# Hybrid layer of attention, gated recurrence and a gated embedding output

A Trainium2 kernel in Tile, and a series of changes to it. Each change is traced through the code, then its result is given.

The kernel computes projections, an eight-head attention, a four-head gated recurrence, up-projections and a gated embedding product for 512 positions of width 1024. Products that need precision split each fp32 operand into a float32r high part and a remainder, and `mm3` sums three of the four partial products in PSUM. The tensor engine is scheduled by hand in the order in which the code is written: Python generators such as `attention` and `recurrence` are resumed by `tick` against a modelled clock, so their matmuls fall between those of the projections. Attention runs 24 steps, where `scores` writes a probability tile and `transposed` reads it, in this version through the copy that `divide` makes, `LAG` steps later, and `out_values` closes each pair of heads. SBUF tiles share slots by tag with the counts in `BUFS`, PSUM has eight banks under the tags `mm`, `g` and `a`, and Tile orders all accesses by its dependency tracking.

## The inputs

The reference program's inputs, by name, type and shape:

~~~text
x: float32 [1, 512, 1024]
p: float32 [1, 1, 512, 256]
norm_gain: float32 [1, 1024]
w_in: float32 [1, 1024, 6144]
q_norm_gain: float32 [1, 64]
k_norm_gain: float32 [1, 64]
rel_bias: float32 [32, 8]
hgrn_lb_logits: float32 [1, 512]
hgrn_out_gain: float32 [1, 512]
w_up_a: float32 [1, 512, 1024]
w_up_b: float32 [1, 512, 1024]
w_out: float32 [1, 1024, 1024]
w_ple: float32 [1, 256, 1024]
w_ple_gate: float32 [1, 1024, 1024]
~~~

## The kernel

This version passes the check below. Parts that the changes do not touch are left out, as marked.

~~~python
import math
from contextlib import ExitStack
import numpy as np
import concourse.bass as bass
import concourse.tile as tile
from concourse import mybir
from concourse._compat import with_exitstack
from concourse.masks import make_identity
F32 = mybir.dt.float32
R = mybir.dt.float32r
I32 = mybir.dt.int32
AF = mybir.ActivationFunctionType
OP = mybir.AluOpType
AX = mybir.AxisListType
S = 512
D = 1024
KD = D // 128
NT = S // 128
HEADS = 8
HPAIRS = 4
GH = 4
PLE = 256
EPS = 1e-6
NEG = -1e30
STEPS4 = (2, 8)
STEPS = ((0, 1), (2,), (3,))
HP = 3.1
AP = 6.4
LAG = 3
H0 = 8.0
XN = 3.0
RT = 8.0
LD = 2
WARM = 8
ONPOOL = (2, 4, 6)
ORDER = [("bg", 0), ("ag", 0), ("bf", 1), ("bg", 1), ("ag", 1), ("gb", 0), ("bf", 2), ("gb", 1), ("gb", 2), ("bg", 2), ("ag", 2),
         ("gb", 3), ("bf", 3), ("gb", 4), ("gb", 5), ("bg", 3), ("ag", 3), ("ga", 0), ("ga", 1), ("gb", 6), ("gb", 7),
         ("ga", 4), ("ga", 2), ("ga", 3), ("ga", 5), ("ga", 6), ("ga", 7)] + [("ub", i) for i in range(KD)]
PAIRS = (0, 4, 1, 5, 2, 6, 3, 7)
HALF = S // 2
AHEAD = 150
ENG = {mybir.EngineType.PE}
FIRST = {mybir.EngineType.Activation, mybir.EngineType.DVE, mybir.EngineType.SP}
NSMALL = 18
@with_exitstack
def hybrid_layer_kernel(
    ctx: ExitStack,
    tc: tile.TileContext,
    xT: bass.AP,
    pT: bass.AP,
    smalls: bass.AP,
    brow: bass.AP,
    masks: bass.AP,
    w_tok: bass.AP,
    w_tr: bass.AP,
    w_up: bass.AP,
    w_o: bass.AP,
    w_g: bass.AP,
    w_p: bass.AP,
    out: bass.AP,
):
    nc = tc.nc
    V, A, G, PE = nc.vector, nc.scalar, nc.gpsimd, nc.tensor
    cst = ctx.enter_context(tc.tile_pool(name="cst", bufs=1))
    sb = ctx.enter_context(tc.tile_pool(name="sb", bufs=1))
    psum = ctx.enter_context(tc.tile_pool(name="psum", bufs=1, space=bass.MemoryType.PSUM))
    ctx.enter_context(tc.manual_schedule(engines=ENG))
    BUFS = {"w": 2, "wh": 3, "wl": 3, "A": 16, "R": 4, "X": 16, "YB": 8, "H": 10, "T": 3, "Q": 4, "QM": 2, "QX": 2, "KT": 2, "P": 2, "PC": 2, "PT": 2,
            "PT0": 2, "PT2": 2, "SG": 4, "YS": 1, "VV": 8, "s32": 1, "st": 1, "ps": 8}
    def unit(tag, name, dt=F32, shape=(128, 512)):
        return sb.tile(list(shape), dt, tag=tag, bufs=BUFS[tag], name=name)
    def bank(tag, name):
        return psum.tile([128, 512], F32, tag=tag, bufs={"mm": 4, "g": 2, "a": 2}[tag], name=name)
    now = [0.0]
    sides = []
    done = set()
    def spawn(gen, after=0.0):
        sides.append([now[0] + after, gen])
    def run_due():
        again = True
        while again:
            again = False
            for s_ in list(sides):
                w = s_[0]
                if callable(w):
                    if not w():
                        continue
                elif w > now[0]:
                    continue
                again = True
                try:
                    y = next(s_[1])
                    s_[0] = y if callable(y) else now[0] + y
                except StopIteration:
                    sides.remove(s_)
    def tick(us):
        now[0] += us
        run_due()
    def cost(us):
        now[0] += us
    sm = cst.tile([128, NSMALL], F32, name="sm")
    with tc.high_priority():
        nc.scalar.dma_start(sm, smalls)
    A.preload_act_table_set("natural_log_exp_and_others")
    mkf = cst.tile([128, 32 + 32 * 7], F32, name="mkf")
    xr = []
    def load_x(k0, k1):
        for k in range(k0, k1):
            t = unit("H", f"xr{k}")
            nc.sync.dma_start(t, xT[:, k, :])
            xr.append(t)
    warm = bank("g", "warm")
    one = nc.const_aps.tensor(1.0, (128, 128), F32)
    for i in range(WARM):
        PE.matmul(warm[:, 0:128], one, one, start=True, stop=True)
    epsc = cst.tile([128, 1], F32, name="epsc")
    V.memset(epsc, EPS)
    onec = cst.tile([128, 1], F32, name="onec")
    V.memset(onec, 1.0)
    identf = unit("YS", "identf")
    make_identity(nc, identf[:, 0:128])
    identr = cst.tile([128, 128], R, name="identr")
    G.tensor_copy(identr, identf[:, 0:128])
    ident = identr.bitcast(F32)
    sc = cst.tile([128, NT, 128], F32, name="sc")
    G.memset(sc, 0.0)
    gain = sm[:, 0:8]
    kgain = sm[:, 9:10]
    ogain = sm[:, 10:14]
    lbl = sm[:, 14:18]
    eye = mkf[:, 0:32]
    mk = mkf[:, 32:].bitcast(I32).rearrange("p (l t) -> p l t", l=7)
    qgain = cst.tile([128, 1], F32, name="qgain")
    lb = cst.tile([128, 6, GH], F32, name="lb")
    lbv, ln1mlb = lb[:, 3], lb[:, 5]
    def lower_bound():
        V.tensor_scalar(qgain, sm[:, 8:9], 0.125, None, op0=OP.mult)
        V.tensor_copy(lb[:, 0], lbl)
        V.tensor_sub(lb[:, 1], lbl, lb[:, 0])
        A.activation(lb[:, 1], lb[:, 1], AF.Exp)
        V.reciprocal(lb[:, 2], lb[:, 1])
        V.tensor_mul(lb[:, 2], lb[:, 1], lb[:, 2])
        V.tensor_sub(lb[:, 3], lb[:, 2], lb[:, 2])
        V.tensor_scalar(lb[:, 4], lb[:, 3], -1.0, 1.0, op0=OP.mult, op1=OP.add)
        A.activation(lb[:, 5], lb[:, 4], AF.Ln)
    pinned = {}
    def pin(op, engine="V"):
        if engine in pinned:
            tc.add_manual_dep(op.ins, pinned[engine].name,
                              mybir.DependencyInfo(mybir.DependencyClass.NoSync, mybir.DependencyReason.DATA))
        pinned[engine] = op.ins
    def split(hi, lo, src):
        A.activation(hi, src, AF.Copy)
        V.tensor_tensor(lo, src, hi.bitcast(F32), op=OP.subtract)
    def scale_split(hi, lo, src, g):
        A.activation(hi, src, AF.Copy, scale=g)
        V.scalar_tensor_tensor(lo, src, g, hi.bitcast(F32), op0=OP.mult, op1=OP.subtract)
    wseq, wraw, wtile, wpos = [], [], [], [0]
    def w_sequence():
        for g in (2, 3, None, 0, 1):
            if g is None:
                wseq.extend([(w_tr[0], KD, 128), (w_tr[4], KD, 128)])
            else:
                wseq.extend((w_tok[g, kp], 2, 512) for kp in range(4))
        for kind, i in ORDER:
            if kind == "bf":
                wseq.extend([(w_tr[i], KD, 128), (w_tr[4 + i], KD, 128)])
            elif kind == "ub":
                wseq.append((w_up[i, 1], 4, 128))
            else:
                wseq.append((w_tr[{"bg": 12, "ag": 8, "ga": 16, "gb": 24}[kind] + i], KD, 128))
        for n in range(KD):
# ... lines 173 to 176 left out
    def w_load(upto):
        while len(wraw) <= min(upto, len(wseq) - 1):
            ap, kn, cols = wseq[len(wraw)]
            raw = unit("w", f"wf{len(wraw)}", shape=(128, kn, cols))
            nc.sync.dma_start(raw, ap)
            wraw.append(raw)
    def w_split(upto):
        while len(wtile) <= min(upto, len(wseq) - 1):
            i = len(wtile)
            w_load(i)
            ap, kn, cols = wseq[i]
            hi = unit("wh", f"wh{i}", R, (128, kn, cols))
            lo = unit("wl", f"wl{i}", R, (128, kn, cols))
            with tc.high_priority(offset=AHEAD):
                A.activation(hi, wraw[i], AF.Copy)
                pin(V.tensor_tensor(lo, wraw[i], hi.bitcast(F32), op=OP.subtract))
            wtile.append((hi, lo))
    def weight(ap, ahead=LD):
        i = wpos[0]
        wpos[0] += 1
        assert wseq[i][0] is ap or str(wseq[i][0]) == str(ap), i
        w_load(i + ahead)
        w_split(i + ahead)
        return wtile[i]
    def mm3(ps, wh, wl, xh, xl, kn, us=0.227):
        n, tot = 0, 3 * kn
        for k in range(kn):
            for a, b in ((wh, xh), (wh, xl), (wl, xh)):
                PE.matmul(ps, a[:, k, :], b[k], start=(n == 0), stop=(n == tot - 1))
                n += 1
            tick(3 * us)
    def sigmoid(dst, src):
        A.activation(dst, src, AF.Exp, scale=-1.0)
        A.activation(dst, dst, AF.Ln, bias=onec[:, 0:1])
        A.activation(dst, dst, AF.Exp, scale=-1.0)
    def rsqrt(y, t, ms):
        A.activation(t, ms, AF.Ln, bias=epsc[0:t.shape[0], 0:1])
        A.activation(y, t, AF.Exp, scale=-0.5)
        V.scalar_tensor_tensor(t, ms, EPS, y, op0=OP.add, op1=OP.mult)
        V.tensor_tensor(t, t, y, op=OP.mult)
        V.tensor_scalar(t, t, -0.5, 1.5, op0=OP.mult, op1=OP.add)
        V.tensor_tensor(y, y, t, op=OP.mult)
# ... lines 219 to 231 left out
    rt = cst.tile([128, NT], F32, name="rt")
    n16 = [cst.tile([128, 16], F32, name=f"n16{c}") for c in "syt"]
    def x_gain(k0, k1):
        for k in range(k0, k1):
            h_ = unit("A", f"gh{k}", R)
            l_ = unit("A", f"gl{k}", R)
            scale_split(h_, l_, xr[k], gain[:, k:k + 1])
            gh.append(h_)
            gl.append(l_)
    def w_halves(i):
        hi = unit("wh", f"wh{i}", R, (128, 2, 512))
        lo = unit("wl", f"wl{i}", R, (128, 2, 512))
        wtile.append((hi, lo))
        for kk in range(2):
            if i == 0 and kk == 0:
                V.tensor_copy(hi[:, kk], wraw[i][:, kk])
                yield
                V.tensor_tensor(lo[:, kk], wraw[i][:, kk], hi[:, kk].bitcast(F32), op=OP.subtract)
            else:
                split(hi[:, kk], lo[:, kk], wraw[i][:, kk])
            yield
    ssum = unit("YB", "ssum")
    def x_square(k):
        if k == 0:
            A.activation(ssum, xr[0], AF.Square)
            return
        t = unit("YB", f"xsq{k}")
        A.activation(t, xr[k], AF.Square)
        V.tensor_tensor(ssum, ssum, t, op=OP.add)
    def column_norms(src, n, name, tag):
# ... lines 262 to 275 left out
        V.transpose(z, u)
        return y, z
    def x_norm():
        with tc.high_priority(offset=AHEAD):
            y, rstd = column_norms(ssum, D, "xn", "YB")
            for g in range(4):
                V.tensor_copy(rt[32 * g:32 * g + 32], y[0:32].rearrange("p (t g) -> p t g", g=4)[:, :, g])
            x_normalise(rstd)
        yield RT
        for t in range(NT):
            A.activation(vb[t], vb[t], AF.Copy, scale=rt[:, t:t + 1])
    def x_normalise(rstd):
        with tc.manual_schedule(engines={mybir.EngineType.DVE}):
            def scaled(k):
                if k < KD and k not in ONPOOL:
                    V.scalar_tensor_tensor(xr[k], xr[k], gain[:, k:k + 1], rstd, op0=OP.mult, op1=OP.mult)
# ... lines 292 to 305 left out
    def proj_tr(i, name):
        ws = weight(w_tr[i])
        ps = bank("mm", name)
        mm3(ps, ws[0], ws[1], xh, xl, KD)
        return ps
# ... lines 311 to 327 left out
    def values(banks, name, scale=None):
        v = []
        for t in range(NT):
            v.append(unit("VV", f"{name}v{t}"))
            A.activation(v[t], banks[t], AF.Copy, scale=1.0 if scale is None else scale[:, t:t + 1])
        return v
    def silu_block(i, name):
        ps = proj_tr(i, name)
        t = unit("SG", name + "s")
        sigmoid(t, ps)
        V.tensor_tensor(t, t, ps, op=OP.mult)
        done.add(name)
        return t
# ... lines 341 to 364 left out
    def hgrn_intra(h):
# ... lines 366 to 370 left out
            def v(t, half):
                return t.rearrange("p (n two b) -> p n two b", two=2, b=b)[:, :, half, :]
# ... lines 373 to 381 left out
        def near():
            c2 = cum.rearrange("p (g n two) -> p g n two", n=16, two=2)
            o = qm[:, :, 32:48]
            pin(V.tensor_tensor(o, c2[:, :, :, 1], c2[:, :, :, 0], op=OP.subtract))
            A.activation(o, o, AF.Exp)
            V.tensor_tensor(o, q.rearrange("p g (n two) -> p g n two", two=2)[:, :, :, 1], o, op=OP.mult)
        def fours(b):
            kx = unit("Q", f"hkx{h}_{b}")
            qx = unit("QX", f"hqx{h}_{b}", shape=(128, 16, 48))
            n, m = S // (4 * b), 8 // b
            parts = [(d, 4 - d, e * b) for d, e in ((1, 0), (2, 3), (3, 5))]
            k4 = kx.rearrange("p (n f t) -> p n f t", f=4, t=b)
            c4 = cum.rearrange("p (n f t) -> p n f t", f=4, t=b)
            b4 = kb.rearrange("p (n f t) -> p n f t", f=4, t=b)
            q4 = q.rearrange("p g (m f t) -> p g m (f t)", m=m, f=4)
            x4 = qx.rearrange("p g (m e) -> p (g m) e", m=m)
            y4 = qx.rearrange("p g (m e) -> p g m e", m=m)
            G.memset(k4[:, :, 3, :], 0.0)
            def end(w):
                return c4[:, :, 0:w, b - 1:b].to_broadcast([128, n, w, b])
            pin(V.tensor_tensor(k4[:, :, 0:3], end(3), c4[:, :, 0:3], op=OP.subtract))
            for d, w, e in parts:
# ... lines 404 to 408 left out
            for d, w, e in parts:
                o = y4[:, :, :, e:e + w * b]
                V.tensor_tensor(o, q4[:, :, :, d * b:4 * b], o, op=OP.mult)
            return kx, qx
        s32 = unit("s32", f"s32{h}", shape=(128, NT, 32))
        def pred(li, out, src):
            V.copy_predicated(out(s32), out(mk[:, li, None, :].to_broadcast([128, NT, 32])), src)
        xs = {}
        for b in (64, 32):
            xs[b] = halves(b)
            yield HP
        for b in STEPS4:
            xs[b] = fours(b)
            yield 1.75 * HP
        near()
        yield HP
        kd = unit("KT", f"hkd{h}", shape=(128, 3 * 128))
        cv = cum.rearrange("p (c t) -> p c t", c=NT)
        k3 = kd.rearrange("p (c t) -> p c t", c=3)
        pin(V.tensor_tensor(k3, cv[:, 0:3, 127:128].to_broadcast([128, 3, 128]), cv[:, 0:3, :], op=OP.subtract))
        A.activation(kd, kd, AF.Exp)
        V.tensor_tensor(kd, kd, kb[:, :3 * 128], op=OP.mult)
        yield 2.5
        lpb = bank("g", f"lpb{h}")
        lpa = bank("g", f"lpa{h}")
# ... lines 434 to 437 left out
        for c in range(NT):
            for half in range(2):
                o, i = c * 128, 64 * (c % 2) + 32 * half
                PE.matmul(big[i:i + 32, c // 2, :], xs[64][:, o + 32 * half:o + 32 * half + 32],
                          xs[64][:, o + 64:o + 128], start=True, stop=True)
        for c in range(NT):
            for half in range(2):
                o, i = c * 128 + 64 * half, 64 * (c % 2) + 32 * half
                PE.matmul(big[i:i + 32, 2 + c // 2, 0:32], xs[32][:, o:o + 32], xs[32][:, o + 32:o + 64],
                          start=True, stop=True)
        tiles = [(c, g, slice(32 * g, 32 * g + 32), c * 128 + 32 * g) for c in range(NT) for g in range(4)]
        for b in (8, 2):
            kx, qx = xs[b]
            for c, g, p_, o in tiles:
                PE.matmul(l4[b][p_, c, :], kx[:, o:o + 32], qx[:, 4 * c + g, :], start=True, stop=True)
        for c, g, p_, o in tiles:
            PE.matmul(lnr[p_, c, :], kb[:, o:o + 32], qm[:, 4 * c + g, :], start=True, stop=True)
        cost(1.5)
        A.activation(cum, cum, AF.Exp)
        with tc.high_priority(offset=AHEAD):
# ... lines 458 to 476 left out
    def hgrn_out(h, vb):
        kb, qm, cum, kd = hg[h][:4]
        nk = 3 * 128
        yield 5.0
        kt = bank("g", f"hktp{h}")
        for c in range(3):
            PE.transpose(kt[:, c * 128:c * 128 + 128], kd[:, c * 128:c * 128 + 128], ident)
        cost(0.33)
        kts = unit("KT", f"hkt{h}", shape=(128, 3 * 128))
        A.activation(kts[:, :nk], kt[:, :nk], AF.Copy)
        yield 2.5
        hv = slice(h * 128, h * 128 + 128)
        dsp = bank("g", f"hds{h}")
        for c in range(3):
            PE.matmul(dsp[:, c * 128:c * 128 + 128], kts[:, c * 128:c * 128 + 128], vb[c][:, hv],
                      start=True, stop=True)
        cost(0.65)
        st = unit("st", f"st{h}", shape=(128, 3, 128))
        V.tensor_copy(st[:, 0], dsp[:, 0:128])
        for c in (1, 2):
            e = c * 128 + 127
            V.scalar_tensor_tensor(st[:, c], st[:, c - 1], cum[:, e:e + 1], dsp[:, c * 128:c * 128 + 128],
                                   op0=OP.mult, op1=OP.add)
        yield 3.0
        op_ = bank("g", f"hop{h}")
        for c in range(NT):
            s_ = slice(c * 128, c * 128 + 128)
            PE.matmul(op_[:, s_], vb[c][:, hv], sc[:, c, :], start=True, stop=(c == 0))
            if c:
                PE.matmul(op_[:, s_].rearrange("p (g t) -> p g t", t=32), st[:, c - 1], qm[:, 4 * c:4 * c + 4, 0:32],
                          start=False, stop=True)
        cost(1.5)
        o = unit("YB", f"ho{h}")
        t = unit("Q", f"ht{h}")
        with tc.high_priority(offset=AHEAD):
# ... lines 512 to 515 left out
    def hgrn_gated(h, sbg, res):
        yield lambda: f"bg{h}" in done and (h == 0 or f"yb{h - 1}" in done)
        sb_, o = sbg[h], hg[h][4]
        V.tensor_tensor(sb_, sb_, o, op=OP.mult)
        h_ = unit("YB", f"ybh{h}", R)
        l_ = unit("YB", f"ybl{h}", R)
        split(h_, l_, sb_)
        res.append((h_, l_))
        done.add(f"yb{h}")
    def recurrence(vb, sbg, res):
        for h in range(GH):
            yield lambda: h in hg
            if h == 0:
                yield H0
            yield from hgrn_intra(h)
            yield from hgrn_out(h, vb)
            spawn(hgrn_gated(h, sbg, res))
            yield HP
    def qk_norm(name, banks, g, res):
        raws = []
        ss = cst.tile([128, NT, HEADS], F32, name=name + "ss")
        y = cst.tile([128, NT, HEADS], F32, name=name + "y")
        t_ = cst.tile([128, NT, HEADS], F32, name=name + "t")
        for t in range(NT):
            raw = unit(("P", "PC")[t % 2] if name == "q" else "R", f"{name}r{t}")
            A.activation(raw, banks[t], AF.Copy)
            sq = unit("PT", f"{name}q{t}")
            A.activation(sq, raw, AF.Square)
            V.tensor_reduce(ss[:, t], sq.rearrange("p (h d) -> p h d", h=HEADS), axis=AX.X, op=OP.add)
            raws.append(raw)
        V.tensor_scalar(ss, ss, 1.0 / 64, None, op0=OP.mult)
        rsqrt(y, t_, ss)
        for t in range(NT):
            r3 = raws[t].rearrange("p (h d) -> p h d", h=HEADS)
            V.tensor_tensor(r3, r3, y[:, t, :, None].to_broadcast([128, HEADS, 64]), op=OP.mult)
        yield 14.0
        if name == "q":
            yield from stacked_queries(raws, g, res)
        else:
            res.extend(raws)
        done.add(name)
    def stacked_queries(raws, g, res):
        for i in range(HPAIRS):
            tp = bank("a", f"qtp{i}")
            for t in range(NT):
                PE.transpose(tp[:, t * 128:t * 128 + 128], raws[t][:, i * 128:i * 128 + 128], ident)
            cost(0.44)
            with tc.high_priority(offset=AHEAD):
                for j in range(2):
                    qs = unit("A", f"qs{2 * i + j}", R)
                    own, other = slice(64 * j, 64 * j + 64), slice(64 - 64 * j, 128 - 64 * j)
                    A.activation(qs[own], tp[own], AF.Copy, scale=g[own])
                    V.scalar_tensor_tensor(qs[other], tp[own], g[own], qs[own].bitcast(F32),
                                           op0=OP.mult, op1=OP.subtract)
                    res.append(qs)
            yield 1.5
    def doubled_keys(raws, i):
        tp = bank("a", f"ktp{i}")
        for t in range(NT):
            PE.transpose(tp[:, t * 128:t * 128 + 128], raws[t][:, i * 128:i * 128 + 128], ident)
        cost(0.44)
        res = []
        for j in range(2):
            kh = unit("A", f"kh{2 * i + j}", R)
            kl = unit("A", f"kl{2 * i + j}", R)
            own, other = slice(64 * j, 64 * j + 64), slice(64 - 64 * j, 128 - 64 * j)
            with tc.high_priority(offset=AHEAD):
                scale_split(kh[own], kl[own], tp[own], kgain[own])
            for k_ in (kh, kl):
                nc.sync.dma_start(k_[other].bitcast(F32), k_[own].bitcast(F32))
            res.append((kh, kl))
        return res
    def attention(qn, kraw, va, sags, res):
        kn, scaled = [], []
        def blocks(qbs):
            return [(qb, sum(128 * (b + 1) for b in qbs[:i]), 128 * (qb + 1)) for i, qb in enumerate(qbs)]
        def scores(h, qbs, T):
            sp = bank("a", f"s{h}{qbs[0]}")
            for qb, o, nk in blocks(qbs):
                qs = slice(qb * 128, qb * 128 + 128)
                for i, k_ in enumerate(kn[h]):
                    PE.matmul(sp[:, o:o + nk], qn[h][:, qs], k_[:, :nk], start=(i == 0), stop=(i == 1))
                cost(2 * (nk + 32) / 2400)
            with tc.high_priority(offset=AHEAD):
                pr = unit("P", f"p{h}{qbs[0]}")
                for qb, o, nk in blocks(qbs):
                    p_ = pr[:, o:o + nk]
                    st = unit("ps", f"ps{h}{qb}", shape=(128, 16))
                    V.tensor_tensor_reduce(p_, sp[:, o:o + nk], T[:, nk - 1::-1], -1.0, 3e38,
                                           OP.add, OP.min, st[:, 0:1])
                    A.activation(p_, p_, AF.Exp, bias=st[:, 0:1], scale=-1.0, accum_out=st[:, 1:2])
                    scaled.append((p_, st))
            return pr
        def divide(n):
            if n not in prs:
                return
            with tc.high_priority(offset=AHEAD):
                for _, st in scaled:
                    pin(V.reciprocal(st[:, 2:3], st[:, 1:2]))
                for p_, st in scaled:
                    A.activation(p_, p_, AF.Copy, scale=st[:, 2:3])
                h, i = steps[n]
                w = 128 * sum(qb + 1 for qb in STEPS[i])
                c = unit("PC", f"pc{h}{i}", R)
                nc.scalar.dma_start(c[:, 0:w].bitcast(F32), prs[n][:, 0:w])
                prs[n] = c
            scaled.clear()
        def transposed(h, qbs, pr):
            n = sum(qb + 1 for qb in qbs)
            tp = bank("a", f"pt{h}{qbs[0]}")
            for kb in range(n):
                PE.transpose(tp[:, kb * 128:kb * 128 + 128].bitcast(R), pr[:, kb * 128:kb * 128 + 128], identr)
            cost(0.06 * n)
            pt = unit("PT" if n == NT else f"PT{qbs[0]}", f"ptS{h}{qbs[0]}", shape=(128, n * 128))
            with tc.high_priority(offset=AHEAD):
                A.activation(pt, tp[:, :n * 128], AF.Copy)
            return pt
        def out_values(hp, pts):
            o = bank("mm", f"o{hp}")
            for i, qbs in enumerate(STEPS):
                for qb, o0, nk in blocks(qbs):
                    qs = slice(qb * 128, qb * 128 + 128)
                    for kb in range(qb + 1):
                        for j in range(2):
                            h0 = hp * 128 + 64 * j
                            PE.matmul(o[64 * j:64 * j + 64, qs], va[kb][:, h0:h0 + 64],
                                      pts[2 * hp + j, i][:, o0 + kb * 128:o0 + kb * 128 + 128],
                                      start=(kb == 0), stop=(kb == qb))
            cost(2.5)
            ya = unit("YS", f"ya{hp}")
            V.tensor_tensor(ya, o, sags[hp], op=OP.mult)
            h_ = unit("A", f"yah{hp}", R)
            l_ = unit("A", f"yal{hp}", R)
            split(h_, l_, ya)
            res.append((h_, l_))
            done.add(f"ya{hp}")
        def bias(h):
            t = unit("T", f"bias{h}")
            if h < 2:
                V.tensor_copy(t[:, 0:1], kraw[NT - 1][:, 0:1])
            row = brow[h:h + 1, :]
            nc.sync.dma_start(t, bass.AP(tensor=row.tensor, offset=row.offset, ap=[[1, 128], [1, 512]]))
            return t
        while not {"q", "k"} <= done:
            yield lambda: {"q", "k"} <= done
        T = {0: bias(0), 1: bias(1)}
        kn += doubled_keys(kraw, 0)
        yield 7.0
        NS = len(STEPS)
        steps = [(h, i) for h in range(HEADS) for i in range(NS)]
        prs, pts = {}, {}
        pending = None
        for n in range(len(steps) + LAG + 1):
            if pending is not None:
                while f"ag{pending}" not in done:
                    yield lambda: f"ag{pending}" in done
                out_values(pending, pts)
                pending = None
            if LAG <= n < len(steps) + LAG:
                h, i = steps[n - LAG]
                pts[h, i] = transposed(h, STEPS[i], prs.pop(n - LAG))
                if i == NS - 1 and h % 2:
                    pending = h // 2
            divide(n - 1)
            if n < len(steps):
                h, i = steps[n]
                prs[n] = scores(h, STEPS[i], T[h])
                if i == 1 and h + 2 < HEADS:
                    T[h + 2] = bias(h + 2)
                if i == 1 and h % 2 and h + 1 < HEADS:
                    yield 1.0
                    kn += doubled_keys(kraw, h // 2 + 1)
                yield AP * (1.0 if n >= LAG else 0.8)
            else:
                yield AP * 0.5
    def drain(name):
        while name not in done:
            tick(0.5)
    def start(kp):
        if kp == 0:
            h_ = unit("A", "gh0", R)
            l_ = unit("A", "gl0", R)
            gh.append(h_)
            gl.append(l_)
            w0, w1 = w_halves(0), w_halves(1)
            next(w0)
            scale_split(h_[:, 0:256], l_[:, 0:256], xr[0][:, 0:256], gain[:, 0:1])
            next(w0)
            scale_split(h_[:, 256:512], l_[:, 256:512], xr[0][:, 256:512], gain[:, 0:1])
            t = unit("H", "xr3")
            V.memset(t[:, 0:1], 0.0)
            nc.sync.dma_start(t, xT[:, 3, :])
            xr.append(t)
# ... lines 709 to 725 left out
        elif kp == 2:
# ... lines 727 to 731 left out
            x_square(5)
        else:
            x_square(6)
            x_square(7)
# ... lines 736 to 742 left out
    sb.tile([128, 48], F32, tag="step", bufs=1, name="step")
# ... lines 744 to 747 left out
    def head(i):
        f_ = proj_tr(i, f"bf{i}")
        q_ = proj_tr(4 + i, f"bq{i}")
        with tc.high_priority(offset=AHEAD):
            hgrn_gates(i, f_, q_)
    head(0)
    spawn(qk_norm("q", proj_tok(0, "aq", xh, xl), qgain[:, 0:1], qn))
    spawn(qk_norm("k", proj_tok(1, "ak", xh, xl), kgain, kn))
    spawn(attention(qn, kn, va, sags, ya))
    def up(i, n, ys, name):
        ws = weight(w_up[n, i])
        ps = bank("mm", name)
        mm3(ps, ws[0], ws[1], [y[0] for y in ys], [y[1] for y in ys], 4)
        return ps
    sg = {}
    for kind, i in ORDER:
        if kind == "bf":
            head(i)
        elif kind == "bg":
            sbgs.append(silu_block(12 + i, f"bg{i}"))
        elif kind == "ag":
            sags.append(silu_block(8 + i, f"ag{i}"))
        elif kind == "ub":
            drain(f"yb{GH - 1}")
            ps = up(1, i, yb, f"ub{i}")
            V.tensor_tensor(sg["gb", i], ps, sg["gb", i], op=OP.mult)
        else:
            ps = proj_tr({"ga": 16, "gb": 24}[kind] + i, f"{kind}{i}")
            sg[kind, i] = unit("H" if kind == "gb" else "A" if i < 4 else "R", f"s{kind}{i}")
            sigmoid(sg[kind, i], ps)
    mh, ml = [], []
    for n in range(KD):
        ga, gb = sg["ga", n], sg["gb", n]
        drain(f"ya{HPAIRS - 1}")
        ps = up(0, n, ya, f"ua{n}")
        h_ = unit("YB", f"mh{n}", R)
        l_ = unit("A", f"ml{n}", R)
        with tc.high_priority(offset=AHEAD):
            V.tensor_tensor(ga, ps, ga, op=OP.mult)
            V.tensor_tensor(ga, ga, gb, op=OP.add)
            split(h_, l_, ga)
        mh.append(h_)
        ml.append(l_)
    left, right, lo4, hi4 = slice(0, HALF), slice(HALF, S), slice(0, 4), slice(4, 8)
    def arith(dst, a, b, op):
        pin(V.tensor_tensor(dst, a, b, op=op))
    def add(dst, a, b):
        arith(dst, a, b, OP.add)
    def sub(dst, a, b):
        arith(dst, a, b, OP.subtract)
    def act(dst, src, f=AF.Copy, scale=1.0):
        pin(A.activation(dst, src, f, scale=scale), "A")
    high = act
    def low(h_, l_, src):
        sub(l_, src, h_.bitcast(F32))
    def load(dst, src):
        pin(nc.sync.dma_start(dst, src), "S")
    store = iter(["VV"] * 8 + ["SG"] * 4 + ["P", "PC"] * 2 + ["QM"] * 2 + ["QX"] * 2 + ["R"] * 4)
    hf = [None] * KD
    t12 = [None] * 4
    B = {i: [None] * 4 for i in ("11", "21", "22", "t1", "t2", "t3", "t4")}
    def first_half_terms(k):
        if k < 3:
            tag = ("KT", "PT0", "PT2")[k]
            h_, l_ = (unit(tag, f"b11{c}{k}", R, (128, HALF)) for c in "hl")
        else:
            both = unit("YS", "b11", R)
            h_, l_ = both[:, left], both[:, right]
        high(h_, hf[k][:, left])
        t12[k] = unit("H", f"ta{k}")
        sub(t12[k][:, left], hf[k][:, left], hf[k][:, right])
        low(h_, l_, hf[k][:, left])
        B["11"][k] = (h_, l_)
    def second_half_terms(k):
        top, bot, a = hf[k], hf[k + 4], t12[k]
        b = unit("H", f"tb{k}")
        terms = []
        for src, name, ij in ((a, "ta", ("t1", "t2")), (b, "tb", ("t3", "t4")), (bot, "hh", ("21", "22"))):
            h_, l_ = (unit(next(store), name + c, R) for c in "hl")
            terms.append((h_, l_, src))
            for i, half in zip(ij, (left, right)):
# ... lines 829 to 837 left out
    class Quadrants:
        def __init__(self, p):
            self.p, self.w, self.s = p, {}, {}
        def first(self):
            self.r0 = unit("w", f"gr{self.p}", shape=(128, KD, 128))
            load(self.r0, w_g[self.p])
            return self
        def second(self):
            p = self.p
            if p:
                self.r21, self.r22 = (unit("A", f"gr{c}{p}", shape=(128, 4, 128)) for c in "ab")
                load(self.r21, w_g[p + 4][:, lo4])
                load(self.r22, w_g[p + 4][:, hi4])
            else:
                r1 = unit("w", f"gs{p}", shape=(128, KD, 128))
                load(r1, w_g[p + 4])
                self.r21, self.r22 = r1[:, lo4], r1[:, hi4]
            self.s["22"] = self.r22
            return self
        def sums(self, *names):
            for c in names:
# ... lines 859 to 867 left out
                elif c == "s2":
                    add(dst, self.s["s1"], self.r0[:, lo4])
                else:
                    add(dst, self.s["s2"], self.r0[:, hi4])
        def highs(self, *names):
            for c in names:
                if c == "r0":
                    self.w[c] = (unit("wh", f"gwh{self.p}", R, (128, KD, 128)), unit("wl", f"gwl{self.p}", R, (128, KD, 128)))
                    self.s[c] = self.r0
                else:
                    self.w[c] = tuple(unit("X", f"{c}{e}{self.p}", R, (128, 4, 128)) for e in "hl")
                high(self.w[c][0], self.s[c])
        def lows(self, *names):
            for c in names:
                low(self.w[c][0], self.w[c][1], self.s[c])
        def __getitem__(self, c):
            if c in self.w:
                return self.w[c]
            part = {"11": lo4, "12": hi4}[c]
            return [t[:, part] for t in self.w["r0"]]
    class Embedding:
        def __init__(self, p):
            self.raw = unit("T", f"pw{p}", shape=(128, 2, 2, 128))
            self.halves = [unit("A", f"pw{c}{p}", R, (128, 2, 2, 128)) for c in "hl"]
            load(self.raw, w_p[p])
        def high(self):
            high(self.halves[0], self.raw)
        def low(self):
            low(*self.halves, self.raw)
    ph, pl, pws = [], [], []
    for at, n in enumerate(PAIRS):
# ... lines 899 to 901 left out
        if at == 5:
            W = Quadrants(0).first().second()
# ... lines 904 to 918 left out
        if n < 4:
            first_half_terms(n)
        else:
            second_half_terms(n - 4)
        if at in (2, 3):
# ... lines 924 to 935 left out
    for p in range(4):
        pes = [bank("ag"[p % 2], f"pe{p}{i}") for i in range(2)]
        a, b, c, d = (bank("mm", f"g{i}{p}") for i in "abcd")
        uv, s0, s1 = (unit("YB", f"{i}{p}") for i in ("uv", "sa", "sb"))
        u, v = uv[:, left], uv[:, right]
        last = p == 3
        thirdW = Quadrants(p + 2).first().second() if p < 2 else None
        if p < 2:
            pws.append(Embedding(p + 2))
        def embed(i, *parts):
            h_, l_ = pws[p].halves
            for k in range(2):
                for cols in parts or ((slice(0, S),), (left, right))[k]:
                    for n, (wt, t) in enumerate(((h_, ph), (h_, pl), (l_, ph))):
                        PE.matmul(pes[i][:, cols], wt[:, i, k, :], t[k][:, cols], start=k == n == 0,
                                  stop=k == 1 and n == 2 and (bool(parts) or cols == right))
            tick(1.36 if not parts else 0.68)
        def product(dst, i, j, begin=True):
            n = 0
            for k in range(4):
                bh, bl = B[j][k]
                for wt, bt in ((W[i][0], bh), (W[i][0], bl), (W[i][1], bh)):
                    PE.matmul(dst[:, left], wt[:, k, :], bt, start=begin and n == 0, stop=n == 11, skip_group_check=not begin)
                    n += 1
            tick(1.36)
        def gate(s, sign, cols):
            act(s[:, cols], s[:, cols], AF.Sigmoid, sign)
        def gated(s, i, cols=slice(0, S), p=p, pes=pes):
            arith(s[:, cols], s[:, cols], pes[i][:, cols], OP.mult)
            add(s[:, cols], s[:, cols], hf[p + 4 * i][:, cols])
            load(out[p + 4 * i][:, cols], s[:, cols])
        def first_of_1(u=u, d=d, s1=s1):
            add(s1[:, left], u, d[:, left])
            gate(s1, -1.0, left)
        def first_of_0():
            product(a, "12", "21", False)
            act(s0[:, left], a[:, left], AF.Sigmoid)
        def second_of_0():
            product(c, "s4", "22", False)
            add(s0[:, right], u, c[:, left])
            gate(s0, 1.0, right)
        def second_of_1():
            add(s1[:, right], v, d[:, left])
            gate(s1, -1.0, right)
        def prepare(what, *names):
            if not last:
                getattr(nextW, what)(*names)
# ... lines 983 to 1046 left out
def _blocks(w, kn):
    n = w.shape[1] // 128
    return w.reshape(kn, 128, n, 128).transpose(2, 1, 0, 3)
def _bucket(n):
    if n < 16:
        return n
    return min(31, 16 + int(math.log(n / 16) / math.log(128) * 16))
def kernel(**inputs):
# ... lines 1055 to 1077 left out
    mk[:, 0, :] = _np.tile((keys % 2 == 0) & (queries == keys + 1), (4, 1))
    for i, b in enumerate(STEPS4):
        for d in (1, 2, 3):
            m = (keys // (4 * b) == queries // (4 * b)) & (queries // b - keys // b == d)
            mk[:, 1 + 3 * i + d - 1, :] = _np.tile(m, (4, 1))
    eye = _np.tile(_np.eye(32, dtype=_np.float32), (4, 1))
# ... lines 1084 to 1094 left out
    for name, a in ins:
        a = _np.ascontiguousarray(a)
        arrays[f"in_{name}_dram"] = a
        args.append(nc.dram_tensor(f"in_{name}_dram", a.shape, _mybir.dt.from_np(a.dtype), kind="ExternalInput").ap())
    args.append(nc.dram_tensor("out_0_dram", (KD, 128, S), F32, kind="ExternalOutput").ap())
# ... lines 1100 to 1105 left out
~~~

## The check

Each version is built for the chip and then run in the instruction-level simulator with its race detector on. The run must end, and the outputs must be finite and agree with the reference within bounds. A version can fail by a data race (a PSUM bank conflict among them), a semaphore race, a deadlock, NaN or inf, wrong values, a read of memory that it has not written, or a refusal by the build. The simulator fills memory that was never written with NaN and refuses most reads of bytes that still belong to an earlier tile. Tile gives a tile its slot at its first write; tiles of one tag take their slots in the order in which the code first writes them, while other ready work may be reordered; a deadlock over slots is found when the kernel is built.

## Change 1, to the kernel above

~~~diff
--- before.py
+++ after.py
@@ -25,8 +25,8 @@
 STEPS4 = (2, 8)
 STEPS = ((0, 1), (2,), (3,))
 HP = 3.1
-AP = 6.4
-LAG = 3
+AP = 6.1
+LAG = 2
 H0 = 8.0
 XN = 3.0
 RT = 8.0
@@ -65,7 +65,7 @@
     sb = ctx.enter_context(tc.tile_pool(name="sb", bufs=1))
     psum = ctx.enter_context(tc.tile_pool(name="psum", bufs=1, space=bass.MemoryType.PSUM))
     ctx.enter_context(tc.manual_schedule(engines=ENG))
-    BUFS = {"w": 2, "wh": 3, "wl": 3, "A": 16, "R": 4, "X": 16, "YB": 8, "H": 10, "T": 3, "Q": 4, "QM": 2, "QX": 2, "KT": 2, "P": 2, "PC": 2, "PT": 2,
+    BUFS = {"w": 2, "wh": 3, "wl": 3, "A": 16, "R": 4, "X": 16, "YB": 8, "H": 10, "T": 3, "Q": 4, "QM": 2, "QX": 2, "KT": 2, "P": 4, "PT": 2,
             "PT0": 2, "PT2": 2, "SG": 4, "YS": 1, "VV": 8, "s32": 1, "st": 1, "ps": 8}
     def unit(tag, name, dt=F32, shape=(128, 512)):
         return sb.tile(list(shape), dt, tag=tag, bufs=BUFS[tag], name=name)
@@ -537,7 +537,7 @@
         y = cst.tile([128, NT, HEADS], F32, name=name + "y")
         t_ = cst.tile([128, NT, HEADS], F32, name=name + "t")
         for t in range(NT):
-            raw = unit(("P", "PC")[t % 2] if name == "q" else "R", f"{name}r{t}")
+            raw = unit("P" if name == "q" else "R", f"{name}r{t}")
             A.activation(raw, banks[t], AF.Copy)
             sq = unit("PT", f"{name}q{t}")
             A.activation(sq, raw, AF.Square)
@@ -606,26 +606,19 @@
                     A.activation(p_, p_, AF.Exp, bias=st[:, 0:1], scale=-1.0, accum_out=st[:, 1:2])
                     scaled.append((p_, st))
             return pr
-        def divide(n):
-            if n not in prs:
-                return
+        def divide():
             with tc.high_priority(offset=AHEAD):
                 for _, st in scaled:
                     pin(V.reciprocal(st[:, 2:3], st[:, 1:2]))
                 for p_, st in scaled:
                     A.activation(p_, p_, AF.Copy, scale=st[:, 2:3])
-                h, i = steps[n]
-                w = 128 * sum(qb + 1 for qb in STEPS[i])
-                c = unit("PC", f"pc{h}{i}", R)
-                nc.scalar.dma_start(c[:, 0:w].bitcast(F32), prs[n][:, 0:w])
-                prs[n] = c
             scaled.clear()
         def transposed(h, qbs, pr):
             n = sum(qb + 1 for qb in qbs)
             tp = bank("a", f"pt{h}{qbs[0]}")
             for kb in range(n):
-                PE.transpose(tp[:, kb * 128:kb * 128 + 128].bitcast(R), pr[:, kb * 128:kb * 128 + 128], identr)
-            cost(0.06 * n)
+                PE.transpose(tp[:, kb * 128:kb * 128 + 128], pr[:, kb * 128:kb * 128 + 128], ident)
+            cost(0.11 * n)
             pt = unit("PT" if n == NT else f"PT{qbs[0]}", f"ptS{h}{qbs[0]}", shape=(128, n * 128))
             with tc.high_priority(offset=AHEAD):
                 A.activation(pt, tp[:, :n * 128], AF.Copy)
@@ -666,6 +659,7 @@
         prs, pts = {}, {}
         pending = None
         for n in range(len(steps) + LAG + 1):
+            divide()
             if pending is not None:
                 while f"ag{pending}" not in done:
                     yield lambda: f"ag{pending}" in done
@@ -676,7 +670,7 @@
                 pts[h, i] = transposed(h, STEPS[i], prs.pop(n - LAG))
                 if i == NS - 1 and h % 2:
                     pending = h // 2
-            divide(n - 1)
+                yield AP * 0.4
             if n < len(steps):
                 h, i = steps[n]
                 prs[n] = scores(h, STEPS[i], T[h])
@@ -685,9 +679,7 @@
                 if i == 1 and h % 2 and h + 1 < HEADS:
                     yield 1.0
                     kn += doubled_keys(kraw, h // 2 + 1)
-                yield AP * (1.0 if n >= LAG else 0.8)
-            else:
-                yield AP * 0.5
+            yield AP * (0.6 if n >= LAG else 0.8)
     def drain(name):
         while name not in done:
             tick(0.5)
@@ -802,7 +794,7 @@
         sub(l_, src, h_.bitcast(F32))
     def load(dst, src):
         pin(nc.sync.dma_start(dst, src), "S")
-    store = iter(["VV"] * 8 + ["SG"] * 4 + ["P", "PC"] * 2 + ["QM"] * 2 + ["QX"] * 2 + ["R"] * 4)
+    store = iter(["VV"] * 8 + ["SG"] * 4 + ["P"] * 4 + ["QM"] * 2 + ["QX"] * 2 + ["R"] * 4)
     hf = [None] * KD
     t12 = [None] * 4
     B = {i: [None] * 4 for i in ("11", "21", "22", "t1", "t2", "t3", "t4")}
~~~

The change drops the DMA copy of the probabilities into `PC`, gives `P` four slots, sets `LAG` to 2, calls `divide()` at the top of each attention step, and transposes in fp32 with `ident`. Two things are to be checked: whether `divide` has scaled every tile that `transposed` reads, and whether the four `P` slots cover the live `raw` and `pr` tiles in order.

`scores` appends each `(p_, st)` pair to `scaled`. `divide()` comes first in every step, scales every pair in the list and ends with `scaled.clear()`. Step n thus divides what step n - 1 wrote, while `prs.pop(n - LAG)` hands `transposed` the tile of step n - 2, divided one step before. The loop has 24 + 2 + 1 = 27 steps: the last tile is written at step 23, divided at 24 and transposed at 25, and `out_values` follows at 26. The transposes read 384 or 512 columns, exactly what `blocks` lays out, and `pr`, `tp` and `ident` are all accessed as fp32.

Tag `P` first serves four `raw` tiles, one per slot. `done.add("q")` stands after the last transpose of `stacked_queries`, and attention waits for it, so every reader of a `raw` tile precedes the first `pr`. Later, the `pr` of step n follows the tile of step n - 4, whose transposes were written in step n - 2. At most steps n - 2, n - 1 and n are live: three of four slots.

Verdict: it passes the check.

Result: the version passed the check.

## Change 2, on top of change 1

~~~diff
--- before.py
+++ after.py
@@ -65,7 +65,7 @@
     sb = ctx.enter_context(tc.tile_pool(name="sb", bufs=1))
     psum = ctx.enter_context(tc.tile_pool(name="psum", bufs=1, space=bass.MemoryType.PSUM))
     ctx.enter_context(tc.manual_schedule(engines=ENG))
-    BUFS = {"w": 2, "wh": 3, "wl": 3, "A": 16, "R": 4, "X": 16, "YB": 8, "H": 10, "T": 3, "Q": 4, "QM": 2, "QX": 2, "KT": 2, "P": 4, "PT": 2,
+    BUFS = {"w": 2, "wh": 3, "wl": 3, "A": 16, "R": 4, "X": 16, "YB": 8, "H": 10, "T": 3, "Q": 4, "QM": 2, "QX": 2, "KT": 2, "P": 4, "PC": 1, "PT": 2,
             "PT0": 2, "PT2": 2, "SG": 4, "YS": 1, "VV": 8, "s32": 1, "st": 1, "ps": 8}
     def unit(tag, name, dt=F32, shape=(128, 512)):
         return sb.tile(list(shape), dt, tag=tag, bufs=BUFS[tag], name=name)
@@ -117,10 +117,10 @@
     V.memset(epsc, EPS)
     onec = cst.tile([128, 1], F32, name="onec")
     V.memset(onec, 1.0)
-    identf = unit("YS", "identf")
-    make_identity(nc, identf[:, 0:128])
     identr = cst.tile([128, 128], R, name="identr")
-    G.tensor_copy(identr, identf[:, 0:128])
+    idf = unit("YS", "idf")
+    make_identity(nc, idf[:, 0:128])
+    V.tensor_copy(identr, idf[:, 0:128])
     ident = identr.bitcast(F32)
     sc = cst.tile([128, NT, 128], F32, name="sc")
     G.memset(sc, 0.0)
@@ -613,11 +613,15 @@
                 for p_, st in scaled:
                     A.activation(p_, p_, AF.Copy, scale=st[:, 2:3])
             scaled.clear()
+        def copied(pr):
+            c = unit("PC", f"pc{h}{i}", R)
+            nc.scalar.dma_start(c.bitcast(F32), pr)
+            return c
         def transposed(h, qbs, pr):
             n = sum(qb + 1 for qb in qbs)
             tp = bank("a", f"pt{h}{qbs[0]}")
             for kb in range(n):
-                PE.transpose(tp[:, kb * 128:kb * 128 + 128], pr[:, kb * 128:kb * 128 + 128], ident)
+                PE.transpose(tp[:, kb * 128:kb * 128 + 128].bitcast(R), pr[:, kb * 128:kb * 128 + 128], identr)
             cost(0.11 * n)
             pt = unit("PT" if n == NT else f"PT{qbs[0]}", f"ptS{h}{qbs[0]}", shape=(128, n * 128))
             with tc.high_priority(offset=AHEAD):
@@ -667,7 +671,7 @@
                 pending = None
             if LAG <= n < len(steps) + LAG:
                 h, i = steps[n - LAG]
-                pts[h, i] = transposed(h, STEPS[i], prs.pop(n - LAG))
+                pts[h, i] = transposed(h, STEPS[i], copied(prs.pop(n - LAG)))
                 if i == NS - 1 and h % 2:
                     pending = h // 2
                 yield AP * 0.4
~~~

The change copies each probability tile by DMA into a one-slot `PC` tile before transposing it as float32r with `identr`, and builds `identr` on the vector engine from `idf`. Two things are to be checked: whether the transposes release the single `PC` slot before the next copy needs it, and whether every column of `pr` that the DMA in `copied` reads was written by `scores`.

Each `c` in tag `PC` is written by one DMA and read by the three or four transposes of the same call to `transposed`. The next `copied` stands in the following step, after those transposes, so its DMA waits only for work already written. None of that work needs the new `c`, so one slot suffices.

For `STEPS[0] = (0, 1)`, `blocks` yields offset 0 with 128 keys and offset 128 with 256 keys. `V.tensor_tensor_reduce` thus writes columns 0 to 384 of `p00`, and 384 to 512 get no write. `unit("P", ...)` has 512 columns, and `nc.scalar.dma_start(c.bitcast(F32), pr)` reads them all. Tag `P` has four slots, all used before by the query tiles, so `p00` takes a slot that held one of them. Each query tile was written over all 512 columns, so the last 128 columns still belong to that earlier tile when the first copy reads them. The simulator refuses that read.

On a chip the stale columns would only be carried into `c`: `transposed` reads `n * 128`, here 384, columns.

Verdict: it reads memory that it has not written, or goes out of bounds.

Result: the version read memory that it had not written, or went out of bounds.

~~~text
RuntimeError: Attempt to read data for sbuf tensor p00_1366 (id: 216) accessed memory that's potentially conflicting with
  - qr0_802 (line 71, id: 142)
~~~

## Change 3, on top of change 1

~~~diff
--- before.py
+++ after.py
@@ -25,8 +25,8 @@
 STEPS4 = (2, 8)
 STEPS = ((0, 1), (2,), (3,))
 HP = 3.1
-AP = 6.1
-LAG = 2
+AP = 6.4
+LAG = 3
 H0 = 8.0
 XN = 3.0
 RT = 8.0
@@ -117,11 +117,8 @@
     V.memset(epsc, EPS)
     onec = cst.tile([128, 1], F32, name="onec")
     V.memset(onec, 1.0)
-    identf = unit("YS", "identf")
-    make_identity(nc, identf[:, 0:128])
-    identr = cst.tile([128, 128], R, name="identr")
-    G.tensor_copy(identr, identf[:, 0:128])
-    ident = identr.bitcast(F32)
+    ident = cst.tile([128, 128], F32, name="ident")
+    make_identity(nc, ident)
     sc = cst.tile([128, NT, 128], F32, name="sc")
     G.memset(sc, 0.0)
     gain = sm[:, 0:8]
~~~

The change sets `LAG` to 3 and `AP` to 6.4, and builds `ident` directly as an fp32 constant tile in place of `identf`, `identr` and the bitcast. Two things are to be checked: whether every transpose gets a fully written `ident` of a dtype that suits its operands, and whether the four `P` slots hold the tiles that wait between `scores` and `transposed`.

`ident = cst.tile([128, 128], F32, name="ident")` is a tile of its own in pool `cst`, and `make_identity(nc, ident)` fills the whole of it before any transpose is written. Its readers in the printed lines are `hgrn_out` with `kd`, `stacked_queries` and `doubled_keys` with `raws`, and `transposed` with `pr`. All of these come from `unit` with the default `dt=F32`, and every `bank` is F32, so input, identity and output agree. Tile makes each transpose wait for the writes of `ident`.

With `LAG = 3`, step n first calls `divide()`, then transposes the tile of step n - 3, then writes its own `pr`. The tiles of n - 1 and n - 2 wait, that of n - 3 may still be in reading, and that of n is new: four tiles, four slots. The slot due for reuse is that of n - 4, whose transposes were written in step n - 1. The loop has 24 + 3 + 1 = 28 steps, so the tile of step 23 is divided at 24, transposed at 26, and `out_values` runs at 27.

Verdict: it passes the check.

Result: the version passed the check.

## Change 4, on top of change 3

~~~diff
--- before.py
+++ after.py
@@ -25,8 +25,8 @@
 STEPS4 = (2, 8)
 STEPS = ((0, 1), (2,), (3,))
 HP = 3.1
-AP = 6.4
-LAG = 3
+AP = 6.1
+LAG = 2
 H0 = 8.0
 XN = 3.0
 RT = 8.0
@@ -656,7 +656,6 @@
         prs, pts = {}, {}
         pending = None
         for n in range(len(steps) + LAG + 1):
-            divide()
             if pending is not None:
                 while f"ag{pending}" not in done:
                     yield lambda: f"ag{pending}" in done
~~~

The change sets `LAG` to 2 and `AP` to 6.1, and removes the call of `divide()` at the top of the attention loop. Two things are to be checked: whether the `P` and `PT` slots are released in time under the shorter lag, and whether the probabilities that `transposed` reads have been divided by the row sums in `st[:, 1:2]`.

At `LAG = 2`, step n transposes the tile of step n - 2 before it writes its own `pr`, so at most three of the four `P` slots are live. A pair of heads fills two slots each of `PT0`, `PT2` and `PT`. `pending` makes `out_values` read all six at the top of the next step, before the next `transposed`. Slots are released in time.

In `scores`, the activation `AF.Exp` with `bias=st[:, 0:1], scale=-1.0` leaves exp(minimum - p) in `p_`, so the largest entry of a row is 1. `accum_out=st[:, 1:2]` collects the row sum, which lies between 1 and `nk`, up to 512. Only `divide` takes the reciprocal of that sum and multiplies `p_` by `st[:, 2:3]`. The deleted line was its only call in `attention`.

`transposed` therefore copies plain exponentials into `pt`, `out_values` multiplies them with `va`, and `ya` takes `o` with only `sags[hp]` applied. Each attention row comes out multiplied by its own row sum, and the wrong values flow through `up(0, n, ya, ...)` into the output.

Verdict: it gives wrong values.

Result: the version gave wrong values.

~~~text
output 0 (1, 512, 1024): relative error 2.044e-02 (under 2e-2 is asked for); farthest at (0, 126, 953): -1.7241400480270386 for -1.1303133964538574
~~~

## Change 5, on top of change 3

~~~diff
--- before.py
+++ after.py
@@ -25,8 +25,8 @@
 STEPS4 = (2, 8)
 STEPS = ((0, 1), (2,), (3,))
 HP = 3.1
-AP = 6.4
-LAG = 3
+AP = 6.1
+LAG = 2
 H0 = 8.0
 XN = 3.0
 RT = 8.0
@@ -65,7 +65,7 @@
     sb = ctx.enter_context(tc.tile_pool(name="sb", bufs=1))
     psum = ctx.enter_context(tc.tile_pool(name="psum", bufs=1, space=bass.MemoryType.PSUM))
     ctx.enter_context(tc.manual_schedule(engines=ENG))
-    BUFS = {"w": 2, "wh": 3, "wl": 3, "A": 16, "R": 4, "X": 16, "YB": 8, "H": 10, "T": 3, "Q": 4, "QM": 2, "QX": 2, "KT": 2, "P": 4, "PT": 2,
+    BUFS = {"w": 2, "wh": 3, "wl": 3, "A": 16, "R": 4, "X": 16, "YB": 8, "H": 10, "T": 3, "Q": 4, "QM": 2, "QX": 2, "KT": 2, "P": 2, "PC": 2, "PT": 2,
             "PT0": 2, "PT2": 2, "SG": 4, "YS": 1, "VV": 8, "s32": 1, "st": 1, "ps": 8}
     def unit(tag, name, dt=F32, shape=(128, 512)):
         return sb.tile(list(shape), dt, tag=tag, bufs=BUFS[tag], name=name)
~~~

The change sets `LAG` to 2 and `AP` to 6.1, gives tag `P` two slots instead of four, and adds a two-slot entry `PC` to `BUFS`. Two things are to be checked: whether the four `raw` tiles of `qk_norm("q")` obtain slots while `stacked_queries` still has to read them all, and whether `transposed` frees a `P` slot before `scores` writes the next tile.

The first loop of `qk_norm` runs four times, and for `name == "q"` each `raw` is a `P` tile. Trip 0 fills `qr0` and trip 1 fills `qr1`, which takes both slots. Trip 2 opens with `A.activation(raw, banks[t], AF.Copy)`, the first write of `qr2`, and that needs a third slot.

A slot returns only after the last reader of its tile. For `qr0` that is the transpose for `i = 3` in `stacked_queries`, and before it the in-place multiply by `y`. `y` is made by `rsqrt(y, t_, ss)` from the whole of `ss`, and `V.tensor_reduce(ss[:, t], ...)` for trips 2 and 3 needs `qr2` and `qr3`. Both holders, `qr0` and `qr1`, thus wait for `y`, `y` waits for `qr2`, and `qr2` waits for a holder. The circle is closed.

The second place would hold: in step n the transposes of step n - 2 stand before the write of `pr`, so two slots serve two live tiles. But attention waits for `"q"`, whose tiles already block, so the build ends in a deadlock.

Verdict: it deadlocks.

Result: the version deadlocked.

~~~text
DeadlockException: Deadlock detected!
Tile qr2_810 (needed by I-811, InstActivation from kernel.py::538) is waiting for a slot of tag 'P' of pool 'sb' (bufs=2); all of that tag's slots are held by qr0_800, qr1_805.
Tile wh17_857 (needed by I-859, InstActivation from kernel.py::188) is waiting for a slot of tag 'wh' of pool 'sb' (bufs=3); all of that tag's slots are held by wh14_694, wh15_743, wh16_790.
Tile ak2_786 (needed by I-840, InstMatmult from kernel.py::321) is waiting for a slot of tag 'mm' of pool 'psum' (bufs=4); all of that tag's slots are held by ak0_784, ak1_785, aq2_623, aq3_624.
Tile wf19_1033 (needed by I-1034, InstDMACopy from kernel.py::178) is waiting for a slot of tag 'w' of pool 'sb' (bufs=2); all of that tag's slots are held by wf17_855, wf18_975.
[cut]
~~~
